# A change to a kernel

A Trainium2 kernel in Tile. Each change is traced through the code before it is run; then its result is given, and at the end why.

## The inputs

From the reference program:

~~~python
D_MODEL = 1024
BATCH = 1
SEQ = 2048
DEPTH = 2
GRID_W = 64
CTX_LEN = 256
N_MIXERS = 2
N_RWKV = (DEPTH + N_MIXERS - 1) // N_MIXERS
N_MLA = DEPTH // N_MIXERS
NORM_EPS = 1e-6
RWKV_HEAD = 64
RWKV_HEADS = D_MODEL // RWKV_HEAD
DECAY_LORA = 64
ICLR_LORA = 64
GN_EPS = 64e-5
N_DIR = 2
MLA_HEADS = 16
QK_NOPE = 64
QK_ROPE = 32
V_HEAD = 64
Q_LORA = 384
KV_LORA = 256
MLA_GATE = MLA_HEADS * V_HEAD
MLA_IN = Q_LORA + KV_LORA + QK_ROPE + MLA_GATE
ROPE_THETA = 10000.0
Q_BLOCK = 128
kernel_name = 'hybrid_rwkv7_mla_dit_prefix'
_drawn_inputs = setup_inputs
def setup_inputs(seed: int = 0) -> dict:
    key = jax.random.key(seed)
    ks = iter(jax.random.split(key, 40))
    nrm = lambda shape, scale: scale * jax.random.normal(next(ks), shape, jnp.float32)
    D, NR, NM = D_MODEL, N_RWKV, N_MLA
    return {
        'x': nrm((BATCH, SEQ, D), 1.0),
        'c': nrm((BATCH, D), 1.0),
        'ctx': nrm((BATCH, CTX_LEN, D), 1.0),
        'c_ctx': nrm((D,), 1.0),
        'norm_g': 1.0 + nrm((DEPTH, D), 0.05),
        'mod_w': nrm((DEPTH, D, 3 * D), 0.5 * D ** -0.5),
        'mod_b': nrm((DEPTH, 3 * D), 0.05),
        'rwkv_mu': jax.random.uniform(next(ks), (NR, 6, D), jnp.float32),
        'rwkv_w_in': nrm((NR, 4, D, D), D ** -0.5),
        'rwkv_w0': jax.random.uniform(next(ks), (NR, N_DIR, D), jnp.float32, -6.0, -1.0),
        'rwkv_w1': nrm((NR, N_DIR, D, DECAY_LORA), D ** -0.5),
        'rwkv_w2': nrm((NR, N_DIR, DECAY_LORA, D), 0.5 * DECAY_LORA ** -0.5),
        'rwkv_a0': nrm((NR, N_DIR, D), 0.1),
        'rwkv_a1': nrm((NR, N_DIR, D, ICLR_LORA), D ** -0.5),
        'rwkv_a2': nrm((NR, N_DIR, ICLR_LORA, D), 0.5 * ICLR_LORA ** -0.5),
        'rwkv_k_k': 0.85 + nrm((NR, D), 0.05),
        'rwkv_k_a': 1.0 + nrm((NR, D), 0.05),
        'rwkv_r_k': nrm((NR, RWKV_HEADS, RWKV_HEAD), 0.1),
        'rwkv_lnx_g': 1.0 + nrm((NR, D), 0.05),
        'rwkv_lnx_b': nrm((NR, D), 0.02),
        'rwkv_w_out': nrm((NR, D, D), D ** -0.5),
        'mla_w_in': nrm((NM, D, MLA_IN), D ** -0.5),
        'mla_q_norm_g': 1.0 + nrm((NM, Q_LORA), 0.05),
        'mla_w_qb': nrm((NM, Q_LORA, MLA_HEADS * (QK_NOPE + QK_ROPE)), Q_LORA ** -0.5),
        'mla_kv_norm_g': 1.0 + nrm((NM, KV_LORA), 0.05),
        'mla_w_kvb': nrm((NM, KV_LORA, MLA_HEADS * (QK_NOPE + V_HEAD)), KV_LORA ** -0.5),
        'mla_w_out': nrm((NM, MLA_GATE, D), MLA_GATE ** -0.5),
        'final_g': 1.0 + nrm((D,), 0.05),
    }
def setup_inputs(seed=0):
    import zlib
    import numpy as np
    out = dict(_drawn_inputs(seed))
    spreads = {}
    factors = {'ctx': 3.32,
     'c_ctx': 4.531,
     'norm_g': 3.912,
     'rwkv_w1': 8.0,
     'rwkv_w2': 8.0,
     'rwkv_a0': 8.0,
     'rwkv_k_k': 3.102,
     'rwkv_k_a': 3.37,
     'rwkv_lnx_g': 8.0,
     'rwkv_lnx_b': 8.0,
     'mla_q_norm_g': 8.0,
     'mla_w_qb': 4.229,
     'mla_kv_norm_g': 8.0}
    for name, (base, spread) in spreads.items():
        noise = np.random.default_rng([zlib.crc32(name.encode()), seed]).standard_normal(out[name].shape)
        drawn = base * np.exp(spread * noise) if base else spread * noise
        out[name] = __import__('jax').numpy.asarray(drawn.astype(out[name].dtype))
    for name, factor in factors.items():
        out[name] = (out[name] * factor).astype(out[name].dtype)
    return out
~~~

## The kernel

This version passes the check below. Parts that the changes do not touch are left out, as marked.

~~~python
import itertools
import math
from contextlib import ExitStack
import numpy as np
import concourse.bass as bass
import concourse.bacc as _bacc
import concourse.tile as _tile
from concourse import mybir
from concourse.bass_utils import run_bass_kernel_spmd
F32 = mybir.dt.float32
F32R = mybir.dt.float32r
AF = mybir.ActivationFunctionType
ALU = mybir.AluOpType
PSUM = bass.MemoryType.PSUM
DRAM = bass.MemoryType.DRAM
P = 128
D = 1024
KT = 8
NCTX = 256
SEQ = 2048
T = NCTX + SEQ
NH = 16
HD = 64
C = 32
# ... lines 25 to 29 left out
BLOCKS = [(0, NCTX)] + [(NCTX + 512 * i, 512) for i in range(4)]
# ... lines 31 to 50 left out
def _consts():
# ... lines 52 to 73 left out
    parts = {"ident": ident, "ind": ind.reshape(128, 256), "indt": indt.reshape(128, 1024), "indc": indc.reshape(128, 256), "smask": smask,
# ... lines 75 to 93 left out
def revlast(ap):
    step, n = ap.ap[-1]
# ... lines 96 to 100 left out
class Build:
# ... lines 102 to 105 left out
    def run(self, upto=99):
        nc, tc = self.nc, self.tc
        with ExitStack() as es:
            self.dp = es.enter_context(tc.tile_pool(name="dram", bufs=1, space=DRAM))
            self.cp = es.enter_context(tc.tile_pool(name="persist", bufs=1))
# ... lines 111 to 140 left out
    def params(self):
        nc, ins, cp = self.nc, self.ins, self.cp
# ... lines 143 to 160 left out
        with self.tc.tile_pool(name="pp_sb", bufs=2) as sp, self.tc.tile_pool(name="pp_ps", bufs=2, space=PSUM) as pp:
# ... lines 162 to 192 left out
    def mod_gen(self, groups, ahead, sp, pp, wtile, ptag, rtag):
        nc, ins, cp = self.nc, self.ins, self.cp
# ... lines 195 to 199 left out
        units = [(l, c0, w, n, kt, c) for l, c0, w, n in groups for kt in range(KT) for c in range(0, 4 * w, n)]
        ring = [chunk(*u) for u in units[:ahead]]
        yield
        for j, (l, c0, w, n, kt, c) in enumerate(units):
# ... lines 204 to 207 left out
                ps = pp.tile([P, 512], F32, name="ps_g", tag=ptag)
# ... lines 209 to 220 left out
                pt = pp.tile([P, 4, P], F32, name="ps_g", tag=ptag)
# ... lines 222 to 233 left out
        for l, mc in mcs.items():
# ... lines 235 to 237 left out
            B = cp.tile([P, KT, 2], F32, name=f"modB{l}")
# ... lines 239 to 248 left out
            pg = pp.tile([P, 512], F32, name="ps_g", tag=ptag)[0:16, 0:P]
# ... lines 250 to 279 left out
        ps = pp.tile([P, KT, 8], F32, name="ps_e", tag="ps_l")
# ... lines 281 to 355 left out
        for t0, _ in BLOCKS:
# ... lines 357 to 376 left out
        for eng, k0, k1 in ((nc.vector, 0, dv), (nc.gpsimd, dv, KT)):
# ... lines 378 to 427 left out
    def project_block(self, t0, W, bp, wp, tp, pp, ind, indt, smask, w2d, sol):
        nc, ins, col = self.nc, self.ins, self.col
        nch = W // C
        c0 = t0 // C
# ... lines 432 to 481 left out
        pss = pp.tile([P, 512], F32, name="ps_s", bufs=1)
# ... lines 483 to 526 left out
        pb = pp.tile([P, 512], F32, name="ps_s", bufs=1)
# ... lines 528 to 616 left out
        for _ in sh[0]:
# ... lines 618 to 621 left out
        for _ in range(depth):
# ... lines 623 to 661 left out
                ps = pp.tile([P, 512], F32, name="ps_g")[:, :GB]
# ... lines 663 to 677 left out
        for _ in mod:
            yield BREAK
    def presplit_wout(self):
# ... lines 681 to 683 left out
        with self.tc.tile_pool(name="sc_w", bufs=1, side="right") as fb:
# ... lines 685 to 764 left out
            pt = pp.tile([P, 2, FB], F32, name="ps_g")
# ... lines 766 to 778 left out
    def ro_out(self, fb, pp, st, ws):
# ... lines 780 to 792 left out
        for f in range(KT):
# ... lines 794 to 803 left out
            ps = pp.tile([P, 2, FB], F32, name="ps_g")
            for i in range(2):
                nc.tensor.matmul(ps[:, 1, i * P:(i + 1) * P], xi[:, i, c * P:(c + 1) * P], self.ident, is_transpose=True)
            for k, (hi, lo) in enumerate(w):
# ... lines 808 to 812 left out
            nc.scalar.copy(z, wide(ps[:, 1, :]))
# ... lines 814 to 824 left out
    def ro_norm(self, fb, pp, st):
        nc = self.nc
        na, nb = st["h"]
        sst = pp.tile([P, 2, FB], F32, name="ps_g")
# ... lines 829 to 832 left out
        pr = pp.tile([P, 2, FB], F32, name="ps_g")
        nc.tensor.matmul(pr[0:2, 0, 0:P], r, self.ident, start=True, stop=True)
        rb = fb.tile([2, P], F32, name="r_rb")
        nc.scalar.copy(rb, pr[0:2, 0, 0:P])
# ... lines 837 to 839 left out
    def readout_filler(self, fb, pp, order, mod):
# ... lines 841 to 845 left out
        next(mod)
        while len(self.ro_done) < 2 * len(todo):
            for _ in range(MU):
                next(mod, None)
            for g in list(post):
                if next(g, BREAK) == BREAK:
# ... lines 852 to 854 left out
            if out:
                st, g, _ = out[0]
                next(g)
                out[0][2] += 1
                last = out[0][2] == KT
                if last:
                    out.pop(0)
                    post.append(itertools.chain(g, self.ro_norm(fb, pp, st)))
                    done_o += 1
            for _ in range(2 if last else 1 if done_f else FF):
                if not feat:
                    break
                if feat[0][1] is None:
# ... lines 868 to 871 left out
                    next(feat[0][1])
# ... lines 873 to 876 left out
                next(feat[0][1])
                feat[0][2] += 1
                if feat[0][2] == KT:
                    for _ in mod:
                        pass
                    st = feat.pop(0)[0]
                    out.append([st, self.ro_out(fb, pp, st, ws), 0])
                    next(out[-1][1])
                    done_f += 1
            for _ in range(FS if done_f == 0 and started < 2 else 1):
                if not stats:
                    if started == len(todo) or self.now <= todo[started]["at"]:
                        break
                    stats.append([todo[started], self.ro_stats(fb, todo[started]), 0])
# ... lines 891 to 894 left out
                next(g)
                stats[0][2] += 1
                if c == 7:
                    feat.append([st, None, 0])
# ... lines 899 to 903 left out
    def solve_pool(self, es):
        self.svp = es.enter_context(self.tc.tile_pool(name="solve", bufs=1))
        self.Nd = [self.scr(f"Nd{i}", [32, P, 32]) for i in range(2)]
        self.TT = {}
    def solve(self, n):
# ... lines 909 to 918 left out
        for s in range(31):
            for eng, N, j0, j1 in ((nc.vector, Na, 0, min(s + 1, JS)), (nc.gpsimd, Nb, JS, s + 1)):
# ... lines 921 to 924 left out
                tmp = sp.tile([P, 160 if j0 == 0 else 176], F32, name="tmpa" if j0 == 0 else "tmpb")
                tv = tmp[:, :k * w].rearrange("p (j t) -> p j t", t=w)
# ... lines 927 to 943 left out
    def scan(self, upto):
# ... lines 945 to 947 left out
        with ExitStack() as top:
            top.enter_context(tc.manual_schedule(engines={mybir.EngineType.PE}))
            pg = top.enter_context(tc.tile_pool(name="fl_ps", bufs=2, space=PSUM))
            es = top.enter_context(ExitStack())
            bp = es.enter_context(tc.tile_pool(name="sc_big", bufs=1))
            sp = es.enter_context(tc.tile_pool(name="sc_sb", bufs=2))
            pp = es.enter_context(tc.tile_pool(name="sc_ps", bufs=2, space=PSUM))
# ... lines 955 to 976 left out
            def load_half(d, m):
                if m >= NCH // 2:
                    return
                B = BIG[d][m % 2]
                c0 = min(nat(d, 2 * m), nat(d, 2 * m + 1)) * 64
                for e in range(2):
                    r = slice(e * 64, (e + 1) * 64)
                    nc.sync.dma_start(B[r, e::2, 0, :], self.AR[d][:, r, c0:c0 + 128].rearrange("k p t -> p k t"))
            def load_kb(d, m):
                if m >= NCH // 2:
                    return
                c0 = min(nat(d, 2 * m), nat(d, 2 * m + 1)) * 64
                kb = sp.tile([P, 8, 128], F32, name="kbt", bufs=4)
                nc.sync.dma_start(kb, self.KB[d][:, :, c0:c0 + 128].rearrange("k p t -> p k t"))
# ... lines 991 to 997 left out
            def aa(d, i):
                if i >= NCH:
                    return
                B, k0 = big(d, i)
                ck = slice(k0, k0 + 64)
                kb = KBh[(d, i // 2)]
                with tc.high_priority(HP_AA):
                    ps = [pp.tile([P, 4, 64], F32, name="ps_aa", bufs=3) for _ in range(2)]
                    for p in range(8):
                        for e in range(2):
                            o, r = slice(64 * ((e + p + 1) % 2), 64 * ((e + p + 1) % 2) + 64), slice(64 * e, 64 * e + 64)
                            nc.tensor.matmul(ps[e][o, p // 2, :], kb[r, p, ck], B[r, 2 * p + e, 0, ck], start=True, stop=True)
                    for e in range(2):
                        r = slice(64, 128) if e == 0 else slice(0, 64)
                        for p0 in range(2):
                            o = slice(64 * ((e + p0 + 1) % 2), 64 * ((e + p0 + 1) % 2) + 64)
                            nc.vector.tensor_tensor(B[r, 2 * p0 + e::4, 0, ck], ps[e][o], amask[o, d:d + 1, :].to_broadcast([64, 4, 64]), ALU.mult)
            def tr(d, m, half):
# ... lines 1016 to 1018 left out
                with tc.high_priority(HP_AA):
# ... lines 1020 to 1022 left out
                    for c in range(2):
                        for e in range(2):
                            r = slice(64, 128) if e == 0 else slice(0, 64)
                            nc.scalar.copy(B[r, half * 8 + e:half * 8 + 8:2, 1, c * 64:(c + 1) * 64],
                                           pt[c * 64:(c + 1) * 64, :, e * 64:(e + 1) * 64])
            solve, TT = self.solve, self.TT
            X = {}
            def x_of(d, i):
                (B, k), S = big(d, i), SVU[d][i % 2]
                xp = pp.tile([P, 4, 64], F32, name="ps_xu", bufs=2)
                for h in range(NH):
                    r = slice(32 * (h % 4), 32 * (h % 4) + 32)
                    nc.tensor.matmul(xp[r, h // 4, :], B[:, h, 0, k:k + 32], S[:, h % 2, h // 2, :], start=True, stop=True)
                X[d] = sp.tile([P, 4, 64], F32, name="xs")
                nc.scalar.copy(X[d], xp)
            def u_of(d, i):
                S, tt, c = SVU[d][i % 2], TT[i // CPS], nat(d, i)
                up = pp.tile([P, 4, 64], F32, name="ps_xu", bufs=2)
                for h in range(NH):
                    cls, q = h % 4, h // 4
                    r = slice(32 * cls, 32 * cls + 32)
                    nc.tensor.matmul(up[r, q, :], tt[r, d, q, c % 4, :], X[d][r, q, :], start=True, stop=True)
                for cls in range(4):
                    e = cls % 2
                    ur = slice(96, 128) if e == 0 else slice(32, 64)
# ... lines 1048 to 1050 left out
                    else:
                        nc.scalar.copy(dst, up[32 * cls:32 * cls + 32, :, :])
            def s_of(d, i):
# ... lines 1054 to 1057 left out
                ps = pp.tile([P, 8, 64], F32, name="ps_s", bufs=1)
# ... lines 1059 to 1061 left out
                for e in range(2):
                    r = slice(e * 64, (e + 1) * 64)
                    nc.vector.tensor_tensor(nx[r, e, :, :], ps[r, :, :], self.EC[d][r, :, c:c + 1].to_broadcast([64, 8, 64]), ALU.mult)
            def y_of(d, i):
# ... lines 1066 to 1071 left out
                nc.scalar.copy(ys, yp)
                ylate.append(lambda: nc.scalar.dma_start(self.yd[c // 4][c % 4, d].rearrange("k t x -> (k t) x"), ys.rearrange("p q d -> p (q d)")))
# ... lines 1074 to 1083 left out
            def hp(fn, d, i):
# ... lines 1085 to 1087 left out
            def run_all(g):
                for _ in g:
                    pass
            def filler():
                with tc.tile_pool(name="sc_f", bufs=1, side="right") as fb:
                    yield from self.gate_filler(fb, pg, self.presplit_wout())
                with tc.tile_pool(name="sc_r", bufs=1, side="right") as fb:
# ... lines 1095 to 1104 left out
                    mod = self.mod_gen([(0, 2 * D, 256, D), (1, 0, 384, 1536), (1, 1536, 384, 1536)], 1, fb, pg,
                                       lambda: fb.tile([P, 2 * D], F32, name="modw", tag="f_w", bufs=2), "ps_g", {"tag": "f_w", "bufs": 2})
                    yield from self.readout_filler(fb, pg, order, mod)
            self.credit = 0.0
            fill = filler()
            def fillin(rate):
                self.credit = min(self.credit + rate, rate)
                while self.credit > 0:
                    c = next(fill, BREAK)
# ... lines 1114 to 1125 left out
            next(fill)
# ... lines 1127 to 1133 left out
            sol = iter(())
            for i in range(NCH + 1):
# ... lines 1136 to 1141 left out
                hp(x_of, 0, i)
                hp(s_of, 1, i - 1)
                tr(1, i // 2 + 1, i % 2)
                hp(u_of, 0, i)
                flush_y()
                hp(y_of, 1, i - 1)
                if i % 2:
                    load_kb(1, i // 2 + 2)
                next(sol, None)
                fillin(rate)
                aa(0, i + 1)
                hp(s_of, 0, i)
                next(sol, None)
                refill(1, i - 1)
                hp(x_of, 1, i)
                tr(0, i // 2 + 1, i % 2)
                fillin(rate)
                hp(u_of, 1, i)
                flush_y()
                hp(y_of, 0, i)
                next(sol, None)
                aa(1, i + 1)
                if cc == 1 and 1 < n + 1 < NSB:
                    self.load_tt(n + 1)
                if cc == 0:
                    run_all(sol)
                    sol = solve(n + 2) if n + 2 < NSB else iter(())
                next(sol, None)
            flush_y()
            self.now = 99
# ... lines 1172 to 1178 stand in the diff
    def gate_rows(self, pool, l, i, name):
        nc = self.nc
        g = pool.tile([P, D], F32, name=name, bufs=1)
        nc.sync.dma_start(g, self.gates[l][i:i + 1, :].to_broadcast([P, D]))
        nc.vector.tensor_scalar(g, g, 0.5, None, ALU.mult)
        return g
    def split(self, hi, lo, src, eng=None):
        nc = self.nc
        nc.scalar.copy(hi, src)
        (eng or nc.vector).tensor_tensor(lo, src, hi.bitcast(F32), ALU.subtract)
    MLA_BLOCKS = (BLOCKS[2], BLOCKS[3], BLOCKS[0], BLOCKS[1], BLOCKS[4])
    MLA_UNITS = ((0,), (4, 5), (3, 6), (2, 7), (1, 8))
    @staticmethod
    def units(ap, us):
        z = ap.rearrange("p (m t) -> p m t", t=256)
        return z[:, us[0]:us[-1] + 1:max(1, us[-1] - us[0]), :]
    def mla_in(self, bp, wp, tp, pp, ready):
# ... lines 1196 to 1205 left out
        self.split(kph, kpl, raw[:, :, 0:64], nc.gpsimd)
        plan = []
        for us in self.MLA_UNITS:
# ... lines 1209 to 1211 left out
            plan.append(lat + [("p", 0)] + ([("g", m) for m in range(KT)] if us[0] else []))
# ... lines 1213 to 1223 left out
        def load_h(us, lh, ll):
# ... lines 1225 to 1228 left out
            nc.sync.dma_start(half(rb[:, :W]), self.units(self.rbd.rearrange("(o n) t -> o (n t)", o=1), us).to_broadcast([P, len(us), 256]))
            for k in range(KT):
                hf = tp.tile([P, 512], F32, name="mt", bufs=8)
                for i, u in enumerate(us):
# ... lines 1233 to 1237 left out
                self.split(h[:, :W], l[:, :W], hf[:, :W])
                lh.append(h)
                ll.append(l)
                yield
        def norm(kind, acc, xc, us, W):
# ... lines 1243 to 1251 left out
            def store():
                for i, u in enumerate(us):
                    nc.sync.dma_start(self.latd[:, o:o + nk, 256 * u:256 * u + 256], xc[:, :nk, 256 * i:256 * i + 256])
            late.append(store)
        ws = itertools.chain([next(ws)], ws)
        nxt = [], []
        for k, _ in enumerate(load_h(self.MLA_UNITS[0], *nxt)):
            if k in (7,):
                yield BREAK
        for j, (us, pl) in enumerate(zip(self.MLA_UNITS, plan)):
# ... lines 1262 to 1265 left out
            for i, (kind, m) in enumerate(pl):
                if i + 1 == len(pl) and j + 1 < len(plan):
                    nxt = [], []
                    for _ in load_h(self.MLA_UNITS[j + 1], *nxt):
                        pass
                M = 64 if kind == "p" else P
                hi, lo = (kph, kpl) if kind == "p" else next(ws)
# ... lines 1273 to 1278 left out
                if kind in lats:
# ... lines 1280 to 1290 left out
                    if m == nk - 1:
                        late.append(lambda a=(kind, acc, xc, us, W): norm(*a))
                elif kind == "p":
                    kp = [tp.tile([P, 512], F32, name="mt", bufs=8) for _ in range(2)]
                    if not us[0]:
                        for u in range(2):
                            nc.scalar.copy(kp[u][0:16, :W], ps[32 * u:32 * u + 16, :W])
                    else:
                        self.rope_pair([half(z[0:16, :W]) for z in kp], [half(ps[0:16, :W]), half(ps[32:48, :W])],
                                       [[self.units(self.rope[i][32 * u:32 * u + 16, :], xu) for i in range(2)] for u in range(2)],
                                       [half(tp.tile([P, 512], F32, name="mt", bufs=8)[0:16, :W]) for _ in range(2)])
                    def store(kp=kp, us=us, W=W):
                        for u in range(2):
                            nc.sync.dma_start(self.units(self.kpe[16 * u:16 * u + 16, :], us), half(kp[u][0:16, :W]))
                    late.append(store)
                else:
# ... lines 1307 to 1309 left out
                    def store(th=th, m=m, xu=xu, W=W):
                        nc.sync.dma_start(self.units(self.mG[m], xu), half(th[:, :W]))
                    late.append(store)
# ... lines 1313 to 1315 left out
    def rope_pair(self, out, x, cs, tmp):
        nc = self.nc
        (c0, s0), (c1, s1) = cs
        nc.vector.tensor_tensor(out[0], x[0], c0, ALU.mult)
        nc.vector.tensor_tensor(tmp[0], x[1], s1, ALU.mult)
        nc.vector.tensor_tensor(out[1], x[0], s0, ALU.mult)
        nc.vector.tensor_tensor(tmp[1], x[1], c1, ALU.mult)
        nc.gpsimd.tensor_tensor(out[0], out[0], tmp[0], ALU.subtract)
        nc.gpsimd.tensor_tensor(out[1], out[1], tmp[1], ALU.add)
    def mla_weights(self, bp):
# ... lines 1326 to 1333 left out
        for k in range(3):
            for c, parts in ((slice(0, D), ((0, 64),)), (slice(D, 12 * P), ((64, 16), (80, 16)))):
                raw = bp.tile([P, D], F32, name="wraw", bufs=2)
                o = 0
                for m0, n in parts:
                    nc.sync.dma_start(raw[:, o:o + NH * n].rearrange("p (h m) -> p h m", m=n), wq[k][:, :, m0:m0 + n])
                    o += NH * n
                self.split(wqh[:, k, c], wql[:, k, c], raw[:, :o], nc.gpsimd)
                yield
        for k in range(2):
            for u in range(2):
                rv = bp.tile([P, D], F32, name="wraw", bufs=2)
# ... lines 1346 to 1352 stand in the diff
        def flush():
            todo, late[:] = list(late), []
            for fn in todo:
                fn()
        def tmp():
            return tp.tile([P, 512], F32, name="mt", bufs=8)
        def two(src, W, eng=None):
            h, l = (hp.tile([P, 512], F32R, name="mr", bufs=10)[:, :W] for _ in range(2))
            self.split(h, l, src[:, :W], eng)
            return h, l
        def load(t0, W, res):
            for m in (3, 4, 0, 1, 2) if t0 else (3, 4):
                xc = tmp()
# ... lines 1366 to 1369 left out
                self.split(h[:, :W], l[:, :W], xc[:, :W], nc.vector if m % 2 else nc.gpsimd)
                res[m] = (h, l)
                yield
        def mm3(ps, w, x, W):
            for k, (h, l) in enumerate(x):
# ... lines 1375 to 1377 left out
                nc.tensor.matmul(ps, lo, h[:, :W], start=False, stop=k == len(x) - 1)
        nxt = {}
        for _ in load(*self.MLA_BLOCKS[0], nxt):
            pass
        for j, (t0, W) in enumerate(self.MLA_BLOCKS):
            cur, nxt = nxt, {}
            vx, qx = [cur[3], cur[4]], [cur[m] for m in range(3) if m in cur]
            pre = iter(())
# ... lines 1386 to 1392 stand in the diff
                if not t0:
                    next(pre, None)
                pair = two(ps, W)
                for i, z in enumerate(pair):
                    nc.scalar.dma_start(self.kn[i, p, :, t0:t0 + W].bitcast(F32), z.bitcast(F32))
            for i in range(W // P):
                for n in range(2):
                    ps = pp.tile([P, 512], F32, name="ps_a")
                    for k in range(2):
                        a, b = (z[:, i * P:(i + 1) * P] for z in vx[k])
                        x, y = wkh[:, k, 1, n * 512:(n + 1) * 512], wkl[:, k, 1, n * 512:(n + 1) * 512]
                        nc.tensor.matmul(ps, a, x, start=k == 0, stop=False)
                        nc.tensor.matmul(ps, a, y, start=False, stop=False)
                        nc.tensor.matmul(ps, b, x, start=False, stop=k == 1)
                    flush()
                    vt = tmp()
                    (nc.vector.tensor_copy if n else nc.scalar.copy)(vt, ps)
# ... lines 1410 to 1421 stand in the diff
                        for i, z in enumerate(pair):
                            nc.sync.dma_start(self.qn[i, u, :, xs].bitcast(F32), z.bitcast(F32))
                    late.append(store)
                elif u % 2 == 0:
                    p1 = ps
                else:
                    g = (u - 8) // 2
                    qo = [tmp(), tmp()]
                    self.rope_pair([z[:, :W] for z in qo], [p1[:, :W], ps[:, :W]], [[r[:, xs] for r in self.rope]] * 2,
                                   [tmp()[:, :W] for _ in range(2)])
                    pairs = [two(z, W, nc.gpsimd) for z in qo]
                    def store(g=g, xs=xs, pairs=pairs):
                        for i in range(2):
                            for s in range(2):
                                nc.sync.dma_start(self.qr[8 * g:8 * g + 8, s, 16 * i:16 * i + 16, xs].bitcast(F32), pairs[i][s].bitcast(F32))
# ... lines 1437 to 1444 stand in the diff
        self.kn = self.scrr("kn", [2, KT, P, T])
        self.kpe = self.scr("kpe", [32, T])
        self.V = self.scr("V", [T, D])
        self.mG = self.scr("mG", [KT, P, SEQ])
        self.latd = self.scr("latd", [P, 5, T])
        fill = itertools.chain(fill, [None])
        busy = [True]
        def step():
            c = next(fill)
            if c is None:
                busy[0] = False
            return c
        def ready(us):
            need = {n for u in us for n in (2 * u, 2 * u + 1)}
            while not need <= self.ro_done:
                step()
        with ExitStack() as es:
            cp = es.enter_context(tc.tile_pool(name="ml_c", bufs=1))
            pp = es.enter_context(tc.tile_pool(name="ml_ps", bufs=4, space=PSUM))
            self.m_ones = cp.tile([P, P], F32, name="m_ones")
            nc.vector.memset(self.m_ones, 1.0)
            self.rope = [cp.tile([P, SEQ], F32, name=f"m_rope{i}") for i in range(2)]
            for i in range(2):
                nc.sync.dma_start(self.rope[i], ins["rope"][i])
            wes = es.enter_context(ExitStack())
            prep = None
            bp = es.enter_context(tc.tile_pool(name="ml_big", bufs=1))
            tp = es.enter_context(tc.tile_pool(name="ml_t", bufs=2))
            def weights():
                return self.mla_weights(wes.enter_context(tc.tile_pool(name="ml_wq", bufs=1, side="right")))
            with tc.tile_pool(name="ml_w", bufs=1) as wp:
                credit = 0.0
                for c in self.mla_in(bp, wp, tp, pp, ready):
                    if busy[0]:
                        credit = min(credit + 1.6 * c, 10.0)
                        while credit > 0 and busy[0]:
                            r = step()
                            credit = 0.0 if r in (BREAK, None) else credit - r
                    elif prep is None:
                        prep = weights()
                    else:
                        next(prep, None)
            while busy[0]:
                step()
# ... lines 1489 to 1495 stand in the diff
        NK = T // P
        QG = 512
        NP, NG = NH // 2, SEQ // QG
        WC = 3
        with ExitStack() as es:
            cp = es.enter_context(tc.tile_pool(name="at_c", bufs=1))
            bp = es.enter_context(tc.tile_pool(name="at_k", bufs=2))
            es2 = es.enter_context(ExitStack())
            rp = es2.enter_context(tc.tile_pool(name="at_r", bufs=1))
# ... lines 1505 to 1511 stand in the diff
            idr = rp.tile([P, P], F32R, name="a_idr")
            nc.vector.tensor_copy(idr, self.ident)
            zms = [rp.tile([P, 4, P], F32R, name=f"zm{i}") for i in range(2)]
            for z in zms:
                nc.gpsimd.memset(z.bitcast(F32), 0.0)
# ... lines 1517 to 1561 stand in the diff
                for h2 in range(2):
                    o = 32 + 64 * h2
                    (nc.vector.tensor_copy if h2 else nc.scalar.copy)(qr2[o:o + 1, :], pz[o:o + 1, :])
            def scores(kt, q, k):
                ks = slice(kt * P, (kt + 1) * P)
                ps = pp.tile([P, 2, QG], F32, name="ps_s", bufs=2)
                units = ((k[1], q[0], 64), (k[0], q[1], 64), (kr1, q[2], 64), (k[0], q[0], 64), (kr2, q[3], 33))
                for i, (x, y, n) in enumerate(units):
                    for h2 in range(2):
                        r = slice(64 * h2, 64 * h2 + n)
                        nc.tensor.matmul(ps[:, h2, :], x[r, ks], y[r, :], start=i == 0, stop=i == 4)
                pt = tp.tile([P, 2, QG], F32, name="pt", bufs=9)
                nc.scalar.activation(pt, ps, AF.Exp, scale=SCALE)
                return pt
            def add(st, eng, j, *pts):
                for pt in pts:
                    a = st["acc"].get(j)
                    if a is None:
                        a = st["acc"][j] = tp.tile([P, 2, QG], F32, name=f"acc{j}", bufs=2 - j)
                        st["first"][j] = pt
                    elif j in st["first"]:
                        eng.tensor_tensor(a, st["first"].pop(j), pt, ALU.add)
                    else:
                        eng.tensor_tensor(a, a, pt, ALU.add)
            def av(st, n):
                for _ in range(n):
                    kt, pt = st["pend"].pop(0)
                    for h2 in range(2):
                        hs = slice(h2 * 64, (h2 + 1) * 64)
                        nc.tensor.matmul(st["po"][hs, :], st["v"][:, kt, hs], pt[:, h2, :], start=kt == 0, stop=kt == NK - 1)
            def scaled(st):
                ot = st["ot"] = tp.tile([P, QG], F32, name="ot")
                nc.vector.tensor_tensor(ot, st["po"], st["gt"], ALU.mult)
            def sums(st):
                p, g = st["pg"]
                a = st["acc"][0]
                psm = pp.tile([P, 512], F32, name="ps_p", bufs=3)
                for h2 in range(2):
                    nc.tensor.matmul(psm[h2 * 64:(h2 + 1) * 64, :], ones, a[:, h2, :], start=True, stop=True)
                ri = tp.tile([P, QG], F32, name="ri", bufs=1)
# ... lines 1602 to 1604 left out
                (nc.sync if (p, g) != (NP - 1, NG - 1) else nc.gpsimd).dma_start(self.oT[p, :, g * QG:(g + 1) * QG], ot)
            W = {}
            def wout_split(ks):
                w = ins["mla_w_out"][0]
                dst = {}
                if 0 in ks:
                    h, l = (bp.tile([P, T], F32R, name=n) for n in ("knh", "knl"))
                    u = bp.tile([P, NK, P], F32R, name="av").rearrange("p k d -> p (k d)")
                    for i in range(2):
                        dst[i] = h[:, i * D:(i + 1) * D], l[:, i * D:(i + 1) * D]
                    dst[2] = u[:, 0:D], u[:, D:2 * D]
                for k in ks:
                    hi, lo = W[k] = dst.get(k) or (wl[:, k - WC, 0, :], wl[:, k - WC, 1, :])
# ... lines 1618 to 1640 stand in the diff
            wg = iter(())
            for i, (p, g) in enumerate(work):
                q, k, v = nq, kv, kv[2]
                gt = tp.tile([P, QG], F32, name="gt")
                nc.sync.dma_start(gt, self.mG[p, :, g * QG:(g + 1) * QG])
                st = {"pg": (p, g), "v": v, "gt": gt, "pend": [], "first": {}, "acc": {}}
                bg = iter(())
                if i + 1 < len(work):
                    if g + 1 == NG:
                        kv = nkv
                    nq = fq
                    bg = prepass(nq, kv)
                for kt in range(NK):
                    pt = scores(kt, q, k)
                    st["pend"].append((kt, pt))
                    if kt not in (10, 11, 12):
                        add(st, nc.gpsimd, 0, pt)
                    next(bg, None)
                    if kt == 1:
                        if prev:
                            av(prev, 6)
                            scaled(prev)
                            next(bg, None)
                        if i + 2 < len(work):
                            fq = load_q(*work[i + 2])
                    if kt == 2 and g == 0:
                        if p + 1 < NP:
                            nkv = load_pair(p + 1)
                            if p + 2 == NP:
                                wg = wout_split(range(WC, KT))
                        else:
                            for _ in wg:
                                pass
                            wg = wout_split(range(WC))
                    if kt >= 3:
                        next(wg, None)
                    if kt == 7:
                        if prev:
                            sums(prev)
                        st["po"] = pp.tile([P, QG], F32, name="ps_o")
                        av(st, 6)
                        next(bg, None)
                    if kt == 13:
                        add(st, nc.vector, 1, *(x[1] for x in st["pend"] if x[0] in (10, 11, 12)))
                        av(st, 6)
                        next(bg, None)
                nc.gpsimd.tensor_tensor(st["acc"][0], st["acc"][0], st["acc"][1], ALU.add)
                for _ in bg:
                    pass
# ... lines 1690 to 1693 left out
            for _ in wg:
                pass
            es2.close()
            if upto < 7:
                return
            tp = es.enter_context(tc.tile_pool(name="fi_t", bufs=2, reuse_waits="tile"))
            pp = es.enter_context(tc.tile_pool(name="fi_ps", bufs=2, space=PSUM))
            self.finish(tp, pp, W)
    def finish(self, tp, pp, W):
# ... lines 1703 to 1707 left out
        def load(q0):
            x1 = tp.tile([P, 2, KT, P], F32, name="fx1")
            o = []
            for f in range(KT):
# ... lines 1712 to 1715 left out
                self.split(oh, ol, a, nc.gpsimd)
                o.append((oh, ol))
# ... lines 1718 to 1721 left out
        for q0 in range(0, SEQ, NB):
# ... lines 1723 to 1727 left out
            for i in range(2):
                ts = slice(i * P, (i + 1) * P)
                for n in range(2):
                    sl = slice(n * 512, (n + 1) * 512)
# ... lines 1732 to 1747 left out
                for n in range(2):
                    sl = slice(n * 512, (n + 1) * 512)
                    nc.vector.scalar_tensor_tensor(xt[:, i, sl], xt[:, i, sl], r, fg[:, sl], ALU.mult, ALU.mult)
                    nc.sync.dma_start(self.out[0, q0 + i * P:q0 + (i + 1) * P, sl], xt[:, i, sl])
def kernel(**inputs):
    nc = _bacc.Bacc("TRN2", target_bir_lowering=False, num_devices=1)
    ins = {n: nc.dram_tensor(n, s, F32, kind="ExternalInput").ap() for n, s in _SHAPES.items()}
    extra = {"consts": _CONST, "rope": _ROPE}
    for n, a in extra.items():
        ins[n] = nc.dram_tensor(n, a.shape, F32, kind="ExternalInput").ap()
# ... lines 1758 to 1766 left out
~~~

## The check

Each version is built for the chip and then run in the instruction-level simulator with its race detector on. The run must end, and the outputs must be finite and agree with the reference within bounds. A version can fail by a data race, a semaphore race, a deadlock, NaN or inf, wrong values, a read of memory that it has not written, or a refusal by the build. The simulator fills memory that was never written with NaN and refuses most reads of bytes that still belong to an earlier tile. Tile gives a tile its slot at its first write; tiles of one tag take their slots in the order in which the code first writes them, while other ready work may be reordered; a deadlock over slots is found when the kernel is built.

## Change 1, to the kernel above

~~~diff
--- before.py
+++ after.py
@@ -1172,7 +1172,7 @@
             es.close()
             self.sv.close()
             if upto >= 5:
-                self.mla_project(fill)
+                self.mla_project(fill, pg)
             else:
                 run_all(fill)
     fill_rate = (3.8, 7.5)
@@ -1346,7 +1346,7 @@
                 nc.sync.dma_start(rv.rearrange("p (h m) -> p h m", m=64), wk[k, u])
                 self.split(wkh[:, k, u, :], wkl[:, k, u, :], rv, nc.gpsimd)
                 yield
-    def mla_heads(self, bp, tp, pp, hp):
+    def mla_heads(self, bp, tp, pp, hp, pg):
         nc = self.nc
         wqh, wql, wkh, wkl = self.mw
         late = []
@@ -1386,7 +1386,10 @@
             if j + 1 < len(self.MLA_BLOCKS):
                 pre = load(*self.MLA_BLOCKS[j + 1], nxt)
             xs = slice(t0 - NCTX, t0 - NCTX + W)
+            first = iter(())
             for p in range(8):
+                if p == 2 and j + 1 == len(self.MLA_BLOCKS):
+                    first = self.at_first(hp, pg, tmp)
                 ps = pp.tile([P, 512], F32, name="ps_a")
                 c = slice(p * P, (p + 1) * P)
                 mm3(ps[:, :W], lambda k: (wkh[:, k, 0, c], wkl[:, k, 0, c]), vx, W)
@@ -1410,12 +1413,14 @@
                     def store(vt=vt, i=i, n=n, t0=t0):
                         nc.sync.dma_start(self.V[t0 + i * P:t0 + (i + 1) * P, n * 512:(n + 1) * 512], vt)
                     late.append(store)
+                    next(first, None)
             for u in range(12 if t0 else 0):
                 ps = pp.tile([P, 512], F32, name="ps_a")
                 c = slice(u * P, (u + 1) * P) if u < 8 else slice((8 + (u - 8) // 2 + 2 * (u % 2)) * P, (9 + (u - 8) // 2 + 2 * (u % 2)) * P)
                 mm3(ps[:, :W], lambda k: (wqh[:, k, c], wql[:, k, c]), qx, W)
                 flush()
                 next(pre, None)
+                next(first, None)
                 if u < 8:
                     pair = two(ps, W)
                     def store(u=u, xs=xs, pair=pair):
@@ -1437,8 +1442,10 @@
                     late.append(store)
             for _ in pre:
                 pass
+            for _ in first:
+                pass
         flush()
-    def mla_project(self, fill):
+    def mla_project(self, fill, pg):
         nc, ins, tc = self.nc, self.ins, self.tc
         self.qn = self.scrr("qn", [2, KT, P, SEQ])
         self.qr = self.scrr("qr", [NH, 2, 32, SEQ])
@@ -1489,7 +1496,44 @@
             for _ in prep or weights():
                 pass
             with tc.tile_pool(name="ml_h", bufs=1) as hp:
-                self.mla_heads(bp, tp, pp, hp)
+                self.mla_heads(bp, tp, pp, hp, pg)
+    def maxima(self, qnh, qr1, knh, kr1, mx, z, bank):
+        nc = self.nc
+        units = [[(t, j * 512, 512)] for t in range(4) for j in range(4)]
+        units += [[(t, 2048, 256), (t + 1, 2048, 256)] for t in (0, 2)]
+        for n, parts in enumerate(units):
+            ps = [bank() for _ in range(2)]
+            for o, (t, k0, kw) in enumerate(parts):
+                for x, y, st in ((qnh, knh, True), (qr1, kr1, False)):
+                    for h2 in range(2):
+                        r = slice(64 * h2, 64 * h2 + 64)
+                        nc.tensor.matmul(ps[h2][:, o * kw:(o + 1) * kw], x[r, t * P:(t + 1) * P], y[r, k0:k0 + kw], start=st, stop=not st)
+            for h2 in range(2):
+                t = parts[0][0]
+                if len(parts) == 1:
+                    nc.vector.tensor_reduce(mx[:, h2, t, n % 4:n % 4 + 1], ps[h2], mybir.AxisListType.X, ALU.max)
+                else:
+                    nc.vector.tensor_reduce(mx[:, h2, t:t + 2, 4], ps[h2].rearrange("p (t k) -> p t k", t=2), mybir.AxisListType.X, ALU.max)
+            yield
+        nc.vector.tensor_reduce(z, mx, mybir.AxisListType.X, ALU.max, negate=True)
+        yield
+    def at_first(self, ep, pg, tmp):
+        nc = self.nc
+        kr1 = ep.tile([P, T], F32R, name="e_kr")
+        for c0 in range(0, T, 512):
+            c = slice(c0, min(T, c0 + 512))
+            kf = tmp()[:, 0:c.stop - c0]
+            for r in range(4):
+                nc.sync.dma_start(kf[32 * r:32 * r + 32, :], self.kpe[:, c])
+            nc.scalar.copy(kr1[:, c], kf)
+        knh = ep.tile([P, T], F32R, name="e_kn")
+        qnh, qr1 = (ep.tile([P, 512], F32R, name=n) for n in ("e_qn", "e_qr"))
+        mx = ep.tile([P, 2, 4, 5], F32, name="e_mx")
+        self.z0 = self.cp.tile([P, 4, 2], F32R, name="z0")
+        nc.sync.dma_start(qnh.bitcast(F32), self.qn[0, 0, :, 0:512].bitcast(F32))
+        nc.sync.dma_start(qr1.bitcast(F32), self.qr[0:2, :, :, 0:512].rearrange("h s r t -> (h s r) t").bitcast(F32))
+        nc.sync.dma_start(knh.bitcast(F32), self.kn[0, 0].bitcast(F32))
+        return self.maxima(qnh, qr1, knh, kr1, mx, self.z0.rearrange("p t h -> p h t"), lambda: pg.tile([P, 512], F32, name="ps_g"))
     def attention(self, upto):
         nc, ins, tc = self.nc, self.ins, self.tc
         self.oT = self.scr("oT", [KT, P, SEQ])
@@ -1505,7 +1549,7 @@
             qp = es2.enter_context(tc.tile_pool(name="at_q", bufs=2))
             tp = es2.enter_context(tc.tile_pool(name="at_t", bufs=2))
             pp = es2.enter_context(tc.tile_pool(name="at_ps", bufs=1, space=PSUM))
-            es2.enter_context(tc.manual_schedule(engines={mybir.EngineType.PE, mybir.EngineType.DVE}))
+            es2.enter_context(tc.manual_schedule(engines={getattr(mybir.EngineType, e) for e in ("PE", "DVE", "Activation", "Pool", "SP")}))
             wl = cp.tile([P, KT - WC, 2, D], F32R, name="a_wl")
             ones = rp.tile([P, 64], F32, name="a_ones")
             nc.vector.memset(ones, 1.0)
@@ -1517,45 +1561,35 @@
             zms = itertools.cycle(zms)
             kr1 = rp.tile([P, T], F32R, name="a_kr1")
             kr2 = rp.tile([P, T], F32R, name="a_kr2")
-            def load_pair(p):
+            def load_pair(p, step=T, mid=lambda c0: None):
                 knh = bp.tile([P, T], F32R, name="knh")
                 knl = bp.tile([P, T], F32R, name="knl")
                 v = bp.tile([P, NK, P], F32, name="av")
-                for i, z in enumerate((knh, knl)):
-                    nc.sync.dma_start(z.bitcast(F32), self.kn[i, p].bitcast(F32))
+                for c0 in range(0, T, step):
+                    c = slice(c0, min(T, c0 + step))
+                    for i, z in enumerate((knh, knl)):
+                        nc.sync.dma_start(z[:, c].bitcast(F32), self.kn[i, p, :, c].bitcast(F32))
+                    mid(c0)
                 nc.sync.dma_start(v, self.V[:, p * P:(p + 1) * P].rearrange("(k p) d -> p k d", p=P))
                 return knh, knl, v
             def load_q(p, g):
                 gs = slice(g * QG, (g + 1) * QG)
-                qnh, qnl, qr1, qr2 = (qp.tile([P, QG], F32R, name=n, bufs=2 if n == "qnl" else 3) for n in ("qnh", "qnl", "qr1", "qr2"))
+                qnh, qnl, qr1, qr2 = (qp.tile([P, QG], F32R, name=n, bufs=3) for n in ("qnh", "qnl", "qr1", "qr2"))
                 for i, z in enumerate((qnh, qnl)):
                     nc.sync.dma_start(z.bitcast(F32), self.qn[i, p, :, gs].bitcast(F32))
                 nc.sync.dma_start(qr1.bitcast(F32), self.qr[2 * p:2 * p + 2, :, :, gs].rearrange("h s r t -> (h s r) t").bitcast(F32))
                 for h2 in range(2):
                     nc.sync.dma_start(qr2[64 * h2:64 * h2 + 32, :].bitcast(F32), self.qr[2 * p + h2, 0, :, gs].bitcast(F32))
                 return qnh, qnl, qr1, qr2
-            def prepass(q, k):
+            def prepass(q, k, early=None):
                 qnh, _, qr1, qr2 = q
                 z = next(zms)
-                mx = tp.tile([P, 2, 4, 5], F32, name="mx")
-                units = [[(t, j * 512, 512)] for t in range(4) for j in range(4)]
-                units += [[(t, 2048, 256), (t + 1, 2048, 256)] for t in (0, 2)]
-                for n, parts in enumerate(units):
-                    ps = [pp.tile([P, 512], F32, name="ps_p", bufs=3) for _ in range(2)]
-                    for o, (t, k0, kw) in enumerate(parts):
-                        for x, y, st in ((qnh, k[0], True), (qr1, kr1, False)):
-                            for h2 in range(2):
-                                r = slice(64 * h2, 64 * h2 + 64)
-                                nc.tensor.matmul(ps[h2][:, o * kw:(o + 1) * kw], x[r, t * P:(t + 1) * P], y[r, k0:k0 + kw], start=st, stop=not st)
-                    for h2 in range(2):
-                        t = parts[0][0]
-                        if len(parts) == 1:
-                            nc.vector.tensor_reduce(mx[:, h2, t, n % 4:n % 4 + 1], ps[h2], mybir.AxisListType.X, ALU.max)
-                        else:
-                            nc.vector.tensor_reduce(mx[:, h2, t:t + 2, 4], ps[h2].rearrange("p (t k) -> p t k", t=2), mybir.AxisListType.X, ALU.max)
-                    yield
-                nc.vector.tensor_reduce(z[:, :, 32::64].rearrange("p t h -> p h t"), mx, mybir.AxisListType.X, ALU.max, negate=True)
-                yield
+                if early is not None:
+                    nc.vector.tensor_copy(z[:, :, 32::64], early.bitcast(F32))
+                else:
+                    mx = tp.tile([P, 2, 4, 5], F32, name="mx")
+                    yield from self.maxima(qnh, qr1, k[0], kr1, mx, z[:, :, 32::64].rearrange("p t h -> p h t"),
+                                           lambda: pp.tile([P, 512], F32, name="ps_p", bufs=3))
                 pz = pp.tile([P, 512], F32, name="ps_p", bufs=3)
                 for t in range(4):
                     nc.tensor.matmul(pz[:, t * P:(t + 1) * P], z[:, t, :], idr, start=True, stop=True)
@@ -1618,23 +1652,29 @@
                     for c in (slice(0, 512), slice(512, D)):
                         raw = tp.tile([P, 512], F32, name="wraw")
                         nc.sync.dma_start(raw, w[k * P:(k + 1) * P, c])
-                        yield
+                        for _ in range(3):
+                            yield
                         self.split(hi[:, c], lo[:, c], raw, nc.gpsimd)
                         yield
-            for c0 in range(0, T, 512):
+            def load_kr(c0):
                 c = slice(c0, min(T, c0 + 512))
                 kf = tp.tile([P, 2, QG], F32, name="kf", tag="pt", bufs=9)[:, 0, 0:c.stop - c0]
                 for r in range(4):
                     nc.sync.dma_start(kf[32 * r:32 * r + 32, :], self.kpe[:, c])
-                self.split(kr1[:, c], kr2[:, c], kf, nc.gpsimd)
-            for h2 in range(2):
-                o = 32 + 64 * h2
-                nc.gpsimd.memset(kr2[o:o + 1, :].bitcast(F32), 1.0)
+                self.split(kr1[:, c], kr2[:, c], kf)
+                for h2 in range(2):
+                    o = 32 + 64 * h2
+                    nc.gpsimd.memset(kr2[o:o + 1, c].bitcast(F32), 1.0)
             work = [(p, g) for p in range(NP) for g in range(NG)]
-            kv = load_pair(0)
-            nq = load_q(*work[0])
+            first = []
+            def mid(c0):
+                if c0 == 0:
+                    first.append(load_q(*work[0]))
+                load_kr(c0)
+            kv = load_pair(0, 512, mid)
+            nq = first[0]
             fq = load_q(*work[1])
-            for _ in prepass(nq, kv):
+            for _ in prepass(nq, kv, self.z0):
                 pass
             prev = None
             nkv = None
~~~

### Trace

1. The hunks in order.
- `scan`: `mla_project(fill, pg)` passes the PSUM pool `fl_ps` (tag `ps_g`, 2 bufs).
- `mla_heads`: takes `pg`. At `p == 2` of the last block it calls `at_first`, then advances `first` once per V matmul group and once per `u`, and drains it at the end of the block.
- `mla_project`: signature and call.
- `maxima` and `at_first`: new tiles `e_kr`, `e_kn`, `e_qn`, `e_qr`, `e_mx` in `ml_h`, `z0` in `persist`, `kf` from tag `mt` (8 bufs), banks from `ps_g`.
- `attention`: manual order now covers PE, DVE, Activation, Pool and SP.
- `load_pair`: chunks and a `mid` callback. `load_q`: `qnl` goes from 2 to 3 bufs. `prepass`: `early`, or `maxima`.
- `wout_split`: three yields between the load and the split. `load_kr`: split on DVE, memset per chunk. The prologue is reordered.

2. Is `pg` still open in `mla_project`? The call stands at the indentation of `es.close()`, inside `with ExitStack() as top`, and `pg` is entered on `top`. The other branch, `run_all(fill)`, needs it as well. By the time of `mla_heads`, `while busy[0]: step()` has exhausted `fill`, so no other `ps_g` tile is still being produced. It is open, with both slots free.

3. Who writes what `at_first` reads? `MLA_BLOCKS` is blocks 2, 3, 0, 1, 4, so the last trip is j=4, t0=1792, W=512.
- `self.kn[0, 0]`, all 2304 columns: each trip writes `kn[i, p, :, t0:t0 + W]` directly in the p loop. In trip 4 p=0 is written before p=2, and trips 0 to 3 gave the rest.
- `self.qn[0, 0, :, 0:512]`: block 1 (t0=256, `xs` 0:512) is trip 3. The store of u=0 enters `late` and is issued by `flush()` at u=1.
- `self.qr[0:2, :, :, 0:512]`: group g=0 is stored after u=9 and flushed at u=10. Only the store of u=11 (heads 8 to 15) can still be pending at p=2, and it is not read.
- `self.kpe`: stored through `late` in `mla_in`, whose closing lines are left out. The pass to `mla_heads` comes after that generator is exhausted, and the name is the one `attention` reads.
The program order is right and Tile derives the DRAM dependencies from it.

4. Shapes. `kf` runs over c0 = 0, 512, 1024, 1536, 2048, the last 256 wide; four copies of 32 rows fill 128 partitions. `qr[0:2]` gives 2*2*32 = 128 rows. `at_first` has no `yield`, so it runs at once and returns the generator `maxima`. Its yields are 16 + 2 + 1 = 19; the calls are 4*2 = 8 in the V loop plus 12 in the u loop, 20, and a drain follows. For earlier trips `first = iter(())` makes every `next(first, None)` harmless.

5. Does a two-buffer `ps_g` jam? Unit 0 takes two banks, first written in the order h2=0, h2=1. Each is read by one DVE `tensor_reduce` before the next unit's tiles are written in program order. PE is manual here; unit 1 waits for the reductions of unit 0, which need only PE work already issued. The first unit waits for the load of `e_kn`, which waits for stores fed by earlier PE groups. No cycle.

6. Accumulation flags. In units 16 and 17 two groups share a bank, columns 0:256 and 256:512. The `o` loop is outside the `(qnh, qr1)` loop, so group one is finished before the second `start=True` clears the bits. The Trainium skill's PSUM page says that only bits are cleared, not data, so the first half survives. The row tiles h2=0 and h2=1 go to different banks, as the page's warning on row tiles asks.

7. `z0`. The last reduction writes `[P,2,4]` through `z0.rearrange("p t h -> p h t")` from `mx` `[P,2,4,5]`. Slots: j=0..3 from n%4, and column 4 from the two double units for t = 0,1 and 2,3; all 40 values are written. `tensor_copy(z[:, :, 32::64], early.bitcast(F32))` has `[P,4,2]` on both sides (indices 32 and 96). The value is already rounded, so the copy keeps it. `z0` lives in `self.cp`, which outlives both phases; `modB{l}` is likewise made late there. The other columns of `z` are zero from the memset.

8. `kr2`. Before: one memset each of rows 32 and 96 after all splits. Now each chunk is split on DVE (both inputs start at partition 0, one quadrant) and then rows 32 and 96 of that same chunk are set on Pool. The write-after-write pair is in the right order, and all five chunks cover 2304 columns. `kf` takes 5 of 9 `pt` slots. Each has its readers before the later `pt` tiles.

9. Five engines in program order: can a slot's release stand behind its waiter?
- `pt`, 9 bufs: an iteration starts with 6 pending from `prev`. kt 0 and 1 make 8, `av(prev, 6)` leaves 2; kt 7 makes 8, then 2; kt 13 makes 8, then 2; the end has 6. The DVE add of kt 10 to 12 stands at kt 13 before `av`. The peak is 8.
- q tiles: iteration i holds i, i+1 and, from kt 1, i+2. With 3 bufs the slot is that of i-1, last used at its kt 17. For `qnl` at 2 bufs the SP queue would have waited on the current q; 3 removes that.
- `knh`/`knl`/`av`, 2 bufs: `load_pair(p + 1)` at kt 2; the last `av(prev, 6)` on pair p-1 is at kt 1.
- `gt` (2), `acc0` (2), `acc1` (1), `ps_o` (1): released at kt 1, kt 7, end of iteration, kt 1; each before its successor's first write.
- `ps_p`, 3 bufs: two for a unit, read at once; `psm` and `pz` likewise.
No cycle is found.

10. `wout_split`. Each (k, c) now has 4 yields: 5*2*4 = 40 for k = 3..7. With kt 3..17 there are 15 steps per iteration, so it ends in the third iteration of pair 6, before pair 7 reuses `wg`. The second has 24, finished in two iterations and drained. One `wraw` is live at a time.

11. Space in `attention`, per partition: `wl` 40960; `at_k` 2*27648 = 55296; `at_r` 256 + 512 + 4096 + 18432 = 23296; `at_q` 12*2048 = 24576; `at_t` 36864 + 12288 + 8192 + 2048 + 320 + 4096 = 63808. The sum is 207936 against about 212,800. That leaves about 4,900 bytes for `persist` and the left-out lines. Before it was 2048 less. `ident` is 512, `modB` 64 each, `z0` 32; the rest of `persist` is left out, so the total cannot be closed.

12. Space in `mla_heads`: `ml_h` grows by 9216*2 + 2048*2 + 160 = 22688 beside `mr` at 20480. `ml_w` has been closed before, but its size and that of `ml_big` are left out. No overflow is shown.

13. Weighing. Values, order, slots and flags close on printed lines. The riskiest new access is the early load of `self.kn[0, 0]`, closed by `if p == 2 and j + 1 == len(self.MLA_BLOCKS)` with p=0 already stored. What remains is space in two phases whose totals cannot be formed, which would be a refusal by the build. The forecast is that the version should pass.

Verdict before the run: it passes the check (chance of passing: 80 in 100).

### Result

The version passed the check. It also gave the right result on a Trainium2 chip.

## Why change 1 passed

A near version deadlocked:

~~~text
DeadlockException: Deadlock detected!
Tile qnl_55444 (needed by I-55448, InstDMACopy from kernel.py::1579) is waiting for a slot of tag 'qnl' (without tag= or offset=, a tile's tag is its name) of pool 'at_q' (bufs=2); all of that tag's slots are held by qnl_54502, qnl_54973.
Tile ps_s_55646 (needed by I-55647, InstMatmult from kernel.py::1606) is waiting for a slot of tag 'ps_s' (without tag= or offset=, a tile's tag is its name) of pool 'at_ps' (bufs=2); all of that tag's slots are held by ps_s_55572, ps_s_55624.
If the tiles on a line above must be live at the same time, raise bufs= for their tag or give some of them another tag.
  line 1799, in kernel: with _tile.TileContext(nc) as tc:
~~~

From that version to this one:

~~~diff
--- before.py
+++ after.py
@@ -1575,5 +1575,5 @@
             def load_q(p, g):
                 gs = slice(g * QG, (g + 1) * QG)
-                qnh, qnl, qr1, qr2 = (qp.tile([P, QG], F32R, name=n, bufs=2 if n == "qnl" else 3) for n in ("qnh", "qnl", "qr1", "qr2"))
+                qnh, qnl, qr1, qr2 = (qp.tile([P, QG], F32R, name=n, bufs=3) for n in ("qnh", "qnl", "qr1", "qr2"))
                 for i, z in enumerate((qnh, qnl)):
                     nc.sync.dma_start(z.bitcast(F32), self.qn[i, p, :, gs].bitcast(F32))
~~~

The riskiest line is `load_q` with `bufs=3`, because this change also puts SP and Activation in program order. At kt 1 iteration i issues `fq = load_q(*work[i + 2])`. With three slots it takes the one of q i-1, last read at kt 17 of the previous iteration.

With `bufs=2 if n == "qnl"` the slots belong to q i and q i+1, so the `qnl` load waits for the last `scores` of iteration i, and everything later on SP waits too. The `wraw` load of `wout_split` follows it. In pair 6, g=0, that load is issued at kt 3 and its split at kt 6, after three yields. `nc.scalar.copy(hi, src)` then waits for `wraw`, and the kt 7 `nc.scalar.activation(pt, ps, AF.Exp, scale=SCALE)` stands behind it. Two `ps_s` tiles stay held, and kt 17, which would free `qnl`, is never reached.

The message names both ends: `qnl_55444` waiting on two held slots, and `ps_s_55646` waiting on two more. The link through `wraw` is likely, since the message does not print it. The rule comes from the code and the message. The earlier kernel also had two `qnl` slots, but ordered only PE and DVE manually, so SP and Activation work could be reordered.

The trace in hindsight. Step 9 decided it: "For `qnl` at 2 bufs the SP queue would have waited on the current q; 3 removes that." It stopped there and did not follow the wait through `wraw` and the Activation copy to the `Exp`; its list of tags omits `wraw`.

The recounts agree: 19 yields against 20 calls, a `pt` peak of 8, 40 and 24 steps of `wout_split`, 207936 bytes, 22688 bytes.

Steps 3, 11 and 12 rested in part on left-out lines: the last `kpe` stores, the rest of `persist`, and the sizes of `ml_w` and `ml_big`. The passing build settles the space doubt in both phases. The pass and the right chip result support the `kpe` order.

To carry over. When a change fixes the program order of a DMA queue and a compute engine, check for each prefetch whether its slot is freed before the prefetch is issued. If not, list the later loads on that queue, and see whether an in-order engine needs one of them before it can do the work that frees the slot.
